# A change to a kernel

A Trainium2 kernel in Tile. Each change is traced through the code before it is run; then its result is given, and at the end why.

## The inputs

From the reference program:

~~~python
D_MODEL = 2048
BATCH = 1
SEQ = 512
DEPTH = 1
HEAD_DIM = 128
CONV_WIDTH = D_MODEL // 2
CONV_GROUPS = CONV_WIDTH // HEAD_DIM
DIL_PAIRS = ((128, 1), (512, 4), (2048, 16))
N_DIL = len(DIL_PAIRS)
HEADS_PER_DIL = (D_MODEL // 2) // HEAD_DIM
N_PAT_HEADS = N_DIL * HEADS_PER_DIL
ATTN_OUT_WIDTH = HEADS_PER_DIL * HEAD_DIM
MIX_WIDTH = CONV_WIDTH + ATTN_OUT_WIDTH
QKV_WIDTH = N_PAT_HEADS * HEAD_DIM
PROJ_WIDTH = 3 * CONV_WIDTH + 3 * QKV_WIDTH
SPLITS = [CONV_WIDTH, 2 * CONV_WIDTH, 3 * CONV_WIDTH,
          3 * CONV_WIDTH + QKV_WIDTH, 3 * CONV_WIDTH + 2 * QKV_WIDTH]
D_FF = 256 * (-(-(8 * D_MODEL) // (3 * 256)))
N_BUCKETS = 32
MAX_DISTANCE = 2048
BLK = 128
LN_EPS = 1e-5
ALPHA = (2 * DEPTH) ** 0.25
BETA = (8 * DEPTH) ** -0.25
kernel_name = "hybrid_conv_dilated_attn_deepnorm_layer"
_drawn_inputs = setup_inputs
def setup_inputs(seed: int = 0) -> dict:
    key = jax.random.key(seed)
    ks = jax.random.split(key, 13)
    f32 = jnp.float32
    col_scale = jnp.concatenate([
        jnp.full((CONV_WIDTH,), BETA, f32),
        jnp.ones((2 * CONV_WIDTH + 2 * QKV_WIDTH,), f32),
        jnp.full((QKV_WIDTH,), BETA, f32)])
    return {
        "x": jax.random.normal(ks[0], (BATCH, SEQ, D_MODEL), f32),
        "w_in": jax.random.normal(ks[1], (DEPTH, D_MODEL, PROJ_WIDTH), f32) * (D_MODEL ** -0.5) * col_scale,
        "conv_mix_w": jax.random.normal(ks[2], (DEPTH, 3, CONV_WIDTH), f32) * (3 ** -0.5),
        "w_out": jax.random.normal(ks[3], (DEPTH, MIX_WIDTH, D_MODEL), f32) * (MIX_WIDTH ** -0.5) * BETA,
        "ln1_g": 1.0 + 0.02 * jax.random.normal(ks[4], (DEPTH, D_MODEL), f32),
        "ln1_b": 0.02 * jax.random.normal(ks[5], (DEPTH, D_MODEL), f32),
        "w_up": jax.random.normal(ks[6], (DEPTH, D_MODEL, 2 * D_FF), f32) * (D_MODEL ** -0.5) * BETA,
        "ffn_conv_w": jax.random.normal(ks[7], (DEPTH, 3, 2 * D_FF), f32) * (3 ** -0.5),
        "ffn_conv_b": 0.02 * jax.random.normal(ks[8], (DEPTH, 2 * D_FF), f32),
        "w_down": jax.random.normal(ks[9], (DEPTH, D_FF, D_MODEL), f32) * (D_FF ** -0.5) * BETA,
        "ln2_g": 1.0 + 0.02 * jax.random.normal(ks[10], (DEPTH, D_MODEL), f32),
        "ln2_b": 0.02 * jax.random.normal(ks[11], (DEPTH, D_MODEL), f32),
        "rel_bias": 0.2 * jax.random.normal(ks[12], (N_BUCKETS, N_PAT_HEADS), f32),
    }
def setup_inputs(seed=0):
    import zlib
    import numpy as np
    out = dict(_drawn_inputs(seed))
    spreads = {}
    factors = {'ln1_g': 7.775,
     'ln1_b': 7.433,
     'ffn_conv_b': 8.0,
     'ln2_g': 8.202,
     'ln2_b': 8.328,
     'rel_bias': 8.0}
    for name, (base, spread) in spreads.items():
        noise = np.random.default_rng([zlib.crc32(name.encode()), seed]).standard_normal(out[name].shape)
        drawn = base * np.exp(spread * noise) if base else spread * noise
        out[name] = __import__('jax').numpy.asarray(drawn.astype(out[name].dtype))
    for name, factor in factors.items():
        out[name] = (out[name] * factor).astype(out[name].dtype)
    return out
~~~

## The kernel

This version passes the check below.

~~~python
import functools
import math
from contextlib import ExitStack
import numpy as np
import concourse.bass as bass
import concourse.tile as tile
from concourse import mybir
from concourse.masks import make_identity
from concourse._compat import with_exitstack
F32 = mybir.dt.float32
F32R = mybir.dt.float32r
AF = mybir.ActivationFunctionType
OP = mybir.AluOpType
AX = mybir.AxisListType
P = 128
D = 2048
S = 512
KT = D // P
NH = 8
NCONV = 8
DFF = 5632
FT = DFF // P
ALPHA = 2.0 ** 0.25
EPS = 1e-5
QSCALE = P ** -0.5
NEG = -3.0e38
BLK = 2048
LA, LB = 383, 255
LTOT = LA + 2 * LB
def _pairs():
    out = []
    for j in range(0, NCONV, 2):
        out += [("u", j, 0), ("c", j, 0), ("b", j, 0)]
    for h in range(0, NH, 2):
        for g in range(3):
            out += [("q", h, g), ("k", h, g), ("v", h, g)]
    return out
def _tile_col(kind, a, g):
    if kind in "ubc":
        return {"u": 0, "b": 8, "c": 16}[kind] + a
    return 24 + {"q": 0, "k": 24, "v": 48}[kind] + g * NH + a
PAIRS = _pairs()
NP1 = len(PAIRS)
UNIT = 1024
NWARM = 6
XS, XL, XF, XR = 4, (0, 0, 1, 4), (1, 2, 3, 6), (7, 9, 11, 12)
HF, HR = 3, (6, 8, 10, 12)
RING = 4
RAWS = 3
PRE1, PRE3 = (1, 5), (1, 5)
PROD = {1: ("A11", "B11", "x1"), 5: ("S1", "T1", "x3"), 6: ("S2", "T2", "x1"), 3: ("S4", "B22", "x3"),
        7: ("S3", "T3", "x1"), 4: ("A22", "T4", "x4"), 2: ("A12", "B21", "x2"),
        "a": ("A11", "B11", "x2"), "b": ("A12", "B21", "x2"), "c": ("A11", "B12", "x3"), "d": ("A12", "B22", "x3"),
        "e": ("S3", "B11", "x4"), "g": ("A22", "B21", "x4"), "f": ("S3", "B12", "x1"), "h": ("A22", "B22", "x1")}
SNAP = {1: ("m", 0), 5: ("m", 1), 7: ("n", 0), 6: ("n", 1)}
MAIN = [1, 5, 6, 3, 7, 4, 2]
LAST = [1, 5, 2, 6, 3, 7, 4]
PLAIN = ["bg", "dh", "e", "f"]
def _plain(seq):
    return isinstance(seq[0], str)
def _banks(q):
    return {"m" if PROD[i][2] in ("x1", "x2") else "n" for i in (q if isinstance(q, str) else [q])}
class Chunks:
    def __init__(self, tiles, j):
        self.tiles, self.j = tiles, j
    def __getitem__(self, at):
        k = at[1]
        if isinstance(k, slice):
            return self.tiles[k.start // 2][:, self.j]
        return self.tiles[k // 2][:, self.j, k % 2]
@with_exitstack
def layer_kernel(ctx: ExitStack, tc: tile.TileContext, xT, x, w_in, w_out, w_up, w_down, cw, fw, lnp, lnc, table,
                 onehot, mask, out):
    nc = tc.nc
    ctx.enter_context(tc.manual_schedule())
    mm = nc.tensor.matmul
    const = ctx.enter_context(tc.tile_pool(name="const", bufs=1))
    wpool = ctx.enter_context(tc.tile_pool(name="wpool", bufs=RING))
    psum = ctx.enter_context(tc.tile_pool(name="psum", bufs=1, space=bass.MemoryType.PSUM))
    dram = ctx.enter_context(tc.tile_pool(name="dram", bufs=1, space=bass.MemoryType.DRAM))
    uid = [0]
    def nm(s):
        uid[0] += 1
        return f"{s}_{uid[0]}"
    def mkpool(stack, name, side="left"):
        return stack.enter_context(tc.tile_pool(name=name, bufs=1, reuse_waits="tile", side=side))
    def bank(i):
        return psum.tile([P, 512], F32, tag=f"bk{i}", name=nm(f"bk{i}"))
    free_banks = list(range(8))
    def get_bank():
        i = free_banks.pop(0)
        return i, bank(i)
    qkv_d = dram.tile([NH, P, 9, S], F32, name="qkv_d")
    yc_d = dram.tile([P, NCONV, S], F32, name="yc_d")
    part_d = dram.tile([4, P, 4, 512], F32, name="part_d")
    n_d = dram.tile([4, P, D], F32, name="n_d")
    act_d = dram.tile([P, FT, S], F32, name="act_d")
    seq_d = dram.tile([3, NH, P, 384], F32, name="seq_d")
    stA_d = dram.tile([NH, S, 2], F32, name="stA_d")
    stB_d = dram.tile([NH, S, 2], F32, name="stB_d")
    ident = const.tile([P, P], F32, name="ident")
    cw_t = const.tile([P, NCONV, 3], F32, name="cw_t")
    fw_t = const.tile([P, 2 * FT, 4], F32, name="fw_t")
    gb_t = const.tile([P, KT, 2], F32, name="gb_t")
    raws, ops, extra = [], [], {}
    st = {"load": 0, "front": 0, "back": 0, "used": 0, "ringed": 0, "freed": 0}
    class Raw:
        def __init__(self, src, cols):
            self.src, self.cols, self.left, self.tile = src, cols, 0, None
            raws.append(self)
    def load_ok():
        n = st["load"]
        return n < len(raws) and (n < RAWS or raws[n - RAWS].left == 0)
    def load_next():
        r = raws[st["load"]]
        r.tile = wpool.tile([P, 2 * UNIT], F32, tag="raw", name=nm("raw"), bufs=RAWS)
        nc.sync.dma_start(r.tile[:, :r.cols], r.src)
        st["load"] += 1
    def tt_tile():
        return wpool.tile([P, UNIT], F32, tag="tt", name=nm("tt"), bufs=3)
    class Op:
        def __init__(self, kind, parts, box=None, ext=0):
            self.kind, self.parts, self.box, self.ext = kind, parts, box, ext
            for r, _ in parts:
                r.left += 1
            ops.append(self)
        def view(self, i):
            r, o = self.parts[i]
            while r.tile is None:
                assert load_ok()
                load_next()
            return r.tile[:, o:o + UNIT]
        def front(self):
            v = [self.view(i) for i in range(len(self.parts))]
            if self.kind[0] == "T":
                self.src = tt_tile()
                prev = v[1] if len(v) > 1 else self.box["T1" if self.kind == "T2" else "T2"]
                nc.vector.tensor_sub(self.src, v[0], prev)
                self.box[self.kind] = self.src
            else:
                self.src = v[0]
            if self.ext:
                self.hi = extra[self.ext].tile([P, UNIT], F32R, name=nm("ehi"))
                self.lo = extra[self.ext].tile([P, UNIT], F32R, name=nm("elo"))
            else:
                self.hi = wpool.tile([P, UNIT], F32R, tag="whi", name=nm("whi"), bufs=RING)
                self.lo = wpool.tile([P, UNIT], F32R, tag="wlo", name=nm("wlo"), bufs=RING)
            nc.scalar.activation(self.hi, self.src, AF.Copy)
        def back(self):
            nc.vector.tensor_sub(self.lo, self.src, self.hi.bitcast(F32))
            for r, _ in self.parts:
                r.left -= 1
    def back_upto(n):
        while st["back"] < n:
            ops[st["back"]].back()
            st["back"] += 1
    def pump(upto=None):
        while upto is None or st["front"] < upto:
            while load_ok():
                load_next()
            i = st["front"]
            if i >= len(ops):
                return
            op = ops[i]
            if (op.ext not in extra) if op.ext else (st["ringed"] - st["freed"] >= RING):
                return
            op.front()
            st["front"] += 1
            if not op.ext:
                st["ringed"] += 1
            back_upto(st["front"] - 1)
    def take():
        i = st["used"]
        if st["front"] <= i:
            pump()
        assert st["front"] > i
        back_upto(i + 1)
        st["used"] += 1
        return ops[i]
    def free(op):
        if not op.ext:
            st["freed"] += 1
        pump()
    def wino_ops(src, p, seq):
        if set(seq) <= {1, 2}:
            for q in seq:
                Op("B", [(Raw(src[p, q - 1][:, :UNIT], UNIT), 0)])
            return
        if _plain(seq):
            rows = {}
            for q in seq:
                i, j = int(PROD[q[0]][1][1]) - 1, int(PROD[q[0]][1][2]) - 1
                if i not in rows:
                    rows[i] = Raw(src[p, i], 2 * UNIT)
                Op("B", [(rows[i], j * UNIT)])
            return
        ra, rb = Raw(src[p, 0], 2 * UNIT), Raw(src[p, 1], 2 * UNIT)
        b11, b12, b21, b22 = (ra, 0), (ra, UNIT), (rb, 0), (rb, UNIT)
        parts = {"B11": [b11], "B21": [b21], "B22": [b22], "T1": [b12, b11], "T2": [b22], "T3": [b12, b22],
                 "T4": [b21]}
        box = {}
        for q in seq:
            k = PROD[q][1]
            Op(k, parts[k], box)
    def tm_ops(src, ext=0):
        r = Raw(src, 2 * UNIT)
        for i in range(2):
            Op("W", [(r, i * UNIT)], None, ext)
    def plan(n, nplain, npre):
        pl, wi = range(nplain), range(nplain, nplain + npre)
        seqs = [(p, [1], True) for p in wi] + [(p, ["a", "c"], True) for p in pl] + [(p, [2], True) for p in wi]
        seqs += [(p, PLAIN, False) for p in pl]
        for p in range(nplain, n):
            seqs.append((p, [q for q in (LAST if p == n - 1 else MAIN) if p >= nplain + npre or q > 2], False))
        return seqs
    plan1, plan3 = plan(NP1, *PRE1), plan(FT, *PRE3)
    for p, seq, _ in plan1:
        wino_ops(w_in, p, seq)
    for c in range(4):
        tm_ops(w_out[0, c])
        tm_ops(w_out[1, c])
    for c in range(4):
        tm_ops(w_out[2, c])
    for c in range(4):
        tm_ops(w_out[3, c], 1 if c < 2 else 0)
    for p, seq, _ in plan3:
        wino_ops(w_up, p, seq)
    NQ = FT // 4
    for q in range(NQ):
        for c in range(4):
            tm_ops(w_down[q, c], 2 if q == NQ - 1 and c < 2 else 0)
    def split(hi, lo, src):
        nc.scalar.activation(hi, src, AF.Copy)
        nc.vector.tensor_sub(lo, src, hi.bitcast(F32))
    pending = []
    def later(n, fn):
        pending.append([n, fn])
    def tick(n=1):
        for e in pending:
            e[0] -= n
        due = [e for e in pending if e[0] <= 0]
        pending[:] = [e for e in pending if e[0] > 0]
        for e in due:
            e[1]()
    def flush():
        while pending:
            tick(100)
    pairb = {}
    def region(p, name):
        rg = pairb.setdefault(p, {})
        b = "m" if name in ("x1", "x2") else "n"
        if b not in rg:
            rg[b + "i"], rg[b] = get_bank()
        return rg[b][:, 256:] if name in ("x1", "x3") else rg[b][:, :256]
    def product(p, q, X, last):
        op = take()
        for q in q if isinstance(q, str) else [q]:
            xn, _, reg = PROD[q]
            xh, xl = X[xn]
            first = not _banks(q) & set(pairb.get(p, {}))
            ps = region(p, reg)
            for k in range(8):
                w = slice(k * P, (k + 1) * P)
                mm(ps, op.hi[:, w], xh[:, k], start=first and k == 0, stop=False, skip_group_check=True)
                mm(ps, op.hi[:, w], xl[:, k], start=False, stop=False, skip_group_check=True)
                mm(ps, op.lo[:, w], xh[:, k], start=False, stop=last and k == 7, skip_group_check=True)
        return op
    kept = {}
    def run_pre(pl, X, keep, hook):
        pre = [(p, q) for p, seq, early in pl if early for q in seq]
        for i, (p, q) in enumerate(pre):
            free(product(p, q, X, False))
            if i == len(pre) - 4:
                for r in sorted({p for p, q in pre if q == "a"}):
                    kept[r] = keep()
                    for j, reg in enumerate(("x2", "x3")):
                        nc.scalar.activation(kept[r][:, j], region(r, reg), AF.Copy)
            hook()
    def run_plain(pl, X, otile, done, hook):
        def finish(p):
            o = otile()
            for i, reg in ((0, "x2"), (2, "x3")):
                nc.scalar.activation(o[:, i], region(p, reg), AF.Copy)
            for i, j, reg in ((1, 0, "x4"), (3, 1, "x1")):
                nc.vector.tensor_add(o[:, i], region(p, reg), kept[p][:, j])
            free_banks.extend((pairb[p]["ni"], pairb[p]["mi"]))
            del pairb[p]
            done(p, o)
        for p, seq, pre in pl:
            if pre or not _plain(seq):
                continue
            for i, q in enumerate(seq):
                op = product(p, q, X, not _banks(q) & set().union(*map(_banks, seq[i + 1:])))
                if i == len(seq) - 1:
                    later(2, functools.partial(finish, p))
                free(op)
                tick()
                hook()
    def run_pairs(pl, X, stile, otile, bands, done, hook=None):
        for p, seq, pre in pl:
            if pre or _plain(seq):
                continue
            sn = {b: stile(b).rearrange("p (a t) -> p a t", a=2) for b in "mn"}
            def snap(q):
                b, i = SNAP[q]
                nc.scalar.activation(sn[b][:, i], region(p, PROD[q][2]), AF.Copy)
            if 1 not in seq:
                snap(1)
            box = {"todo": 2}
            def combine(p, b, sn, box):
                if "o" not in box:
                    box["o"] = otile()
                bands(p, box["o"], b, pairb[p][b], sn[b])
                free_banks.append(pairb[p][b + "i"])
                box["todo"] -= 1
                if box["todo"] == 0:
                    del pairb[p]
                    done(p, box["o"])
            sent = set()
            for i, q in enumerate(seq):
                left = set(seq[i + 1:])
                op = product(p, q, X, not _banks(q) & set().union(*map(_banks, left)))
                if q in SNAP:
                    snap(q)
                for b, need in (("m", {7, 2, 5}), ("n", {3, 4, 6, 7})):
                    if b not in sent and not need & left:
                        sent.add(b)
                        later(2, functools.partial(combine, p, b, sn, box))
                free(op)
                tick()
                if hook:
                    hook(p, q)
    def schedule(at):
        n = [0]
        def hook():
            for fn in at.get(n[0], []):
                fn()
            n[0] += 1
        return hook
    def tm_unit(banks, Y, k0, ts, first, last, op):
        for i in range(2):
            yh, yl = Y[k0 + i]
            w = slice(i * 512, (i + 1) * 512)
            for n, t in enumerate(ts):
                tt = slice(t * P, (t + 1) * P)
                mm(banks[n], yh[:, tt], op.hi[:, w], start=first and i == 0, stop=False)
                mm(banks[n], yh[:, tt], op.lo[:, w], start=False, stop=False)
                mm(banks[n], yl[:, tt], op.hi[:, w], start=False, stop=last and i == 1)
    def tm_use(banks, Y, k0, first, last):
        op = take()
        tm_unit(banks, Y, k0, range(4), first, last, op)
        free(op)
    def put(X, name, ks, src):
        nc.scalar.activation(X[name][0][:, ks], src, AF.Copy)
    def low(X, name, ks, src):
        nc.vector.tensor_sub(X[name][1][:, ks], src, X[name][0][:, ks].bitcast(F32))
    def s_raw(pool, n):
        return [pool.tile([P, 2, 2, 256], F32, tag=f"{n}_{i}", name=nm(n)) for i in range(4)]
    def s_alloc(X, pools):
        for n in ("S2", "S4"):
            tiles = [None] * 4
            X[n] = (Chunks(tiles, 0), Chunks(tiles, 1))
        X["pools"] = pools
    def s_first(X, raw, k):
        ks = slice(k, k + 2)
        a11, a21, a22 = raw["S2"][k // 2][:, 0], raw["S4"][k // 2][:, 0], raw["S4"][k // 2][:, 1]
        s3 = tt_tile().rearrange("p (s t) -> p s t", t=256)[:, :2]
        put(X, "A22", ks, a22)
        nc.vector.tensor_sub(s3, a21, a11)
        put(X, "S3", ks, s3)
        low(X, "A22", ks, a22)
        low(X, "S3", ks, s3)
    def s_rest(X, raw, k):
        ks = slice(k, k + 2)
        (a11, a12), (a21, a22) = ([raw[n][k // 2][:, j] for j in range(2)] for n in ("S2", "S4"))
        v = tt_tile().rearrange("p (s t) -> p s t", t=256)
        w = tt_tile().rearrange("p (s t) -> p s t", t=256)
        s1, s2, s4 = v[:, :2], v[:, 2:], w[:, :2]
        nc.vector.tensor_add(s1, a21, a22)
        put(X, "S1", ks, s1)
        nc.vector.tensor_sub(s2, s1, a11)
        nc.vector.tensor_sub(s4, a12, s2)
        for n in ("S2", "S4"):
            X[n][0].tiles[k // 2] = X["pools"][n].tile([P, 2, 2, 256], F32R, tag=f"{n}_{k // 2}", name=nm(n))
        put(X, "S2", ks, s2)
        put(X, "S4", ks, s4)
        low(X, "S1", ks, s1)
        low(X, "S2", ks, s2)
        low(X, "S4", ks, s4)
    def xtile(pool, n):
        return tuple(pool.tile([P, 8, 256], F32R, tag=n + s, name=nm(n + s)) for s in "hl")
    ph1 = ExitStack()
    xp = mkpool(ph1, "xp")
    X = {n: xtile(xp, n) for n in ("A11", "A12", "S1")}
    raw = {n: s_raw(xp, n) for n in ("S2", "S4")}
    X.update((n, xtile(xp, n)) for n in ("S3", "A22"))
    s_alloc(X, {"S2": xp, "S4": xp})
    tps = ExitStack()
    tp = mkpool(tps, "tp1", "right")
    def x_load(i, k):
        nc.sync.dma_start(raw["S2"][k // 2][:, i], xT[:, i, k:k + 2])
    def x_split(i, k):
        n = ("A11", "A12")[i]
        split(X[n][0][:, k:k + 2], X[n][1][:, k:k + 2], raw["S2"][k // 2][:, i])
    wt = tt_tile()[:, :256 + P]
    nc.vector.memset(wt, 0.0)
    nc.scalar.activation(ident[:, 0:1], wt[:, 0:1], AF.Copy)
    i, b = get_bank()
    for _ in range(NWARM):
        mm(b[:, :256], wt[:, :P], wt[:, P:], start=True, stop=True)
    free_banks.insert(0, i)
    def x2_load(i):
        nc.sync.dma_start(raw["S4"][i], xT[:, 2:4, 2 * i:2 * i + 2])
    x_load(0, 0)
    load_next()
    for k in range(2, 8, 2):
        x_load(0, k)
    load_next()
    load_next()
    x2_load(0)
    x_split(0, 0)
    pump(1)
    back_upto(1)
    for k in range(2, 8, 2):
        x_split(0, k)
    pump()
    todo = {}
    def plan_work(i, fn, *args):
        todo.setdefault(i, []).append(functools.partial(fn, *args))
    for i in range(1, 4):
        plan_work(XL[i], x2_load, i)
    for i in range(4):
        plan_work(2 + i // 2, x_load, 1, 2 * i)
        plan_work(XS + i // 2, x_split, 1, 2 * i)
        plan_work(XF[i], s_first, X, raw, 2 * i)
        plan_work(XR[i], s_rest, X, raw, 2 * i)
    hook = schedule(todo)
    def keep1():
        return tp.tile([P, 2, 256], F32, tag="kp", name=nm("kp"), bufs=PRE1[0])
    run_pre(plan1, X, keep1, hook)
    make_identity(nc, ident)
    nc.sync.dma_start(cw_t, cw)
    nc.sync.dma_start(fw_t, fw)
    nc.sync.dma_start(gb_t, lnc)
    def stile1(b):
        return tp.tile([P, 512], F32, tag="s" + b, name=nm("s" + b), bufs=2)
    def otile1():
        return tp.tile([P, 4, 256], F32, tag="o", name=nm("o"), bufs=3)
    def bias_setup(g=0):
        if g == 0:
            held["tb"] = tp.tile([32, 3 * NH], F32, name="tb")
            nc.gpsimd.dma_start(held["tb"], table)
        a, b = [0, LA, LA + LB, LTOT][g:g + 2]
        v = otile1().rearrange("p a b -> p (a b)")
        oh, mk = v[:32, 0:b - a], v[:NH, 512:512 + b - a]
        nc.gpsimd.dma_start(oh, onehot[:, a:b])
        nc.gpsimd.dma_start(mk, mask[:, a:b])
        def finish():
            i, ps = get_bank()
            mm(ps[:NH, :b - a], held["tb"][:, g * NH:(g + 1) * NH], oh, start=True, stop=True)
            nc.vector.tensor_add(mk, ps[:NH, :b - a], mk)
            free_banks.append(i)
            nc.gpsimd.dma_start(seq_d[g, :, :, :b - a], mk[:, None].to_broadcast([NH, P, b - a]))
            if g < 2:
                later(2, lambda: bias_setup(g + 1))
        later(4, finish)
    def bands(p, o, b, ps, sn):
        dst = o[:, 0::3] if b == "m" else o[:, 1:3]
        nc.vector.tensor_add(dst, ps.rearrange("p (a t) -> p a t", a=2), sn)
    def bands1(p, o, b, ps, sn):
        if PAIRS[p][2] == 0:
            return bands(p, o, b, ps, sn)
        ov = o.rearrange("p a t -> p (a t)").rearrange("p (f r m) -> p f r m", f=2, r=4)
        for i in range(2):
            f, h = (i, i) if b == "m" else (i, 1 - i)
            nc.vector.tensor_add(ov[:, f, :, 64 * h:64 * h + 64],
                                 ps[:, 256 * i:256 * i + 256].rearrange("p (m r) -> p r m", r=4),
                                 sn[:, i].rearrange("p (m r) -> p r m", r=4))
    held = {}
    def taps(dst, src, w):
        for sh in (1, 2):
            nc.vector.scalar_tensor_tensor(dst[:, sh:], src[:, :S - sh], w[:, 2 - sh:3 - sh], dst[:, sh:],
                                           op0=OP.mult, op1=OP.add)
    def done1(p, o):
        kind, a, g = PAIRS[p]
        o = o.rearrange("p (f h) t -> p f (h t)", f=2)
        if kind == "u":
            held["u"] = o
        elif kind == "c":
            nc.vector.tensor_mul(o, o, held["u"])
            cc = held["u"]
            for f in range(2):
                nc.scalar.activation(cc[:, f], o[:, f], AF.Copy, scale=cw_t[:, a + f, 2:3])
                later(1 + f, functools.partial(taps, cc[:, f], o[:, f], cw_t[:, a + f]))
            held["c"] = cc
        elif kind == "b":
            nc.vector.tensor_mul(o, o, held["c"])
            nc.gpsimd.dma_start(yc_d[:, a:a + 2], o)
            if a == NCONV - 2:
                bias_setup()
        else:
            slot = 6 + g if kind == "v" else 2 * g + (kind == "k")
            nc.gpsimd.dma_start(qkv_d[a:a + 2, :, slot, :].rearrange("h p t -> p h t"), o)
    run_plain(plan1, X, otile1, done1, hook)
    run_pairs(plan1, X, stile1, otile1, bands1, done1)
    ph1.close()
    ybs, yas, ycs, ats = ExitStack(), ExitStack(), ExitStack(), ExitStack()
    at = mkpool(ats, "at")
    H = {}
    def a_load(h, eng):
        d = H[h] = {}
        d["qk"] = at.tile([P, 6, S], F32, tag="qk", name=nm("qk"), bufs=2)
        d["ba"] = at.tile([P, 384], F32, tag="ba", name=nm("ba"))
        d["bb"] = at.tile([P, 256], F32, tag="bb", name=nm("bb"))
        eng.dma_start(d["qk"], qkv_d[h, :, 0:6, :])
        def toep(g, off, n):
            s = seq_d[g, h]
            return bass.AP(tensor=s.tensor, offset=s.offset + off, ap=[[383, P], [1, n]])
        eng.dma_start(d["ba"][:, 0:P], toep(0, 255, P))
        eng.dma_start(d["ba"][:, P:], toep(0, 127, 256))
        eng.dma_start(d["bb"][:, :P], toep(1, 127, P))
        eng.dma_start(d["bb"][:, P:], toep(2, 127, P))
    def a_loadv(h, eng):
        H[h]["v"] = at.tile([P, 3, S], F32, tag="v", name=nm("v"))
        eng.dma_start(H[h]["v"], qkv_d[h, :, 6:9, :])
    def yc_load(q):
        r = at.tile([P, 4, S], F32, tag="pt", name=nm("ycr"))
        (nc.sync if q else nc.gpsimd).dma_start(r, yc_d[:, 4 * q:4 * q + 4])
        return r
    a_load(0, nc.gpsimd)
    ycr = [yc_load(0)]
    flush()
    tps.close()
    yap = mkpool(yas, "yap", "right")
    ya = [yap.tile([P, 2, S], F32R, tag=f"S2_{i}", name=nm("ya")) for i in range(4)]
    ybp = mkpool(ybs, "ybp", "right")
    yb = ybp.tile([P, 2, 4, S], F32R, name="yb")
    ycp = mkpool(ycs, "ycp", "right")
    yc = [ycp.tile([P, 4, S], F32R, name=nm("yc")) for _ in range(4)]
    Y = []
    for hi, lo in ((yc[0], yc[1]), (yc[2], yc[3])):
        Y += [(hi[:, i], lo[:, i]) for i in range(4)]
    Y += [(ya[i][:, 0], ya[i][:, 1]) for i in range(4)] + [(yb[:, 0, i], yb[:, 1, i]) for i in range(4)]
    def a_scores(h):
        d = H[h]
        qk, ba, bb = d["qk"], d["ba"], d["bb"]
        SA = d["SA"] = at.tile([P, 4, 256], F32, tag="SA", name=nm("SA"), bufs=2)
        SB = d["SB"] = at.tile([P, 4, 256], F32, tag="SB", name=nm("SB"), bufs=2)
        sx = d["st"] = at.tile([P, 2, 8, 2], F32, tag="st", name=nm("st"), bufs=2)
        for pr in range(2):
            ps = bank(4 + pr)
            for i in range(2):
                n = 2 * pr + i
                lo = 0 if n else P
                mm(ps[:, i * 256 + lo:(i + 1) * 256], qk[:, 0, n * P:(n + 1) * P],
                   qk[:, 1, (n - 1) * P + lo:(n + 1) * P], start=True, stop=True)
            if pr == 0:
                nc.vector.scalar_tensor_tensor(SA[:, 0:2].rearrange("p a b -> p (a b)")[:, P:], ps[:, P:], QSCALE,
                                               ba, op0=OP.mult, op1=OP.add)
            else:
                nc.vector.scalar_tensor_tensor(
                    SA[:, 2:4], ps.rearrange("p (a b) -> p a b", a=2), QSCALE,
                    ba[:, None, P:].to_broadcast([P, 2, 256]), op0=OP.mult, op1=OP.add)
        for pr in range(2):
            ps = bank(6 + pr)
            for i in range(2):
                r = 2 * pr + i
                rs = slice(r * P, (r + 1) * P)
                for g in range(2):
                    o = i * 256 + g * P
                    mm(ps[:, o:o + P], qk[:, 2 + 2 * g, rs], qk[:, 3 + 2 * g, rs], start=True, stop=True)
            nc.vector.scalar_tensor_tensor(
                SB[:, 2 * pr:2 * pr + 2], ps.rearrange("p (a b) -> p a b", a=2), QSCALE,
                bb[:, None, :].to_broadcast([P, 2, 256]), op0=OP.mult, op1=OP.add)
        nc.vector.tensor_reduce(sx[:, 0, 0:1, 0], SA[:, 0, P:], axis=AX.X, op=OP.max, negate=True)
        nc.vector.tensor_reduce(sx[:, 0, 1:4, 0], SA[:, 1:], axis=AX.X, op=OP.max, negate=True)
        nc.vector.tensor_reduce(sx[:, 0, 4:8, 0], SB, axis=AX.X, op=OP.max, negate=True)
        for n in range(4):
            lo = 0 if n else P
            nc.scalar.activation(SA[:, n, lo:], SA[:, n, lo:], AF.Exp, bias=sx[:, 0, n, 0:1],
                                 accum_out=sx[:, 0, n, 1:2])
        for n in range(4):
            nc.scalar.activation(SB[:, n], SB[:, n], AF.Exp, bias=sx[:, 0, 4 + n, 0:1],
                                 accum_out=sx[:, 0, 4 + n, 1:2])
        with nc.allow_non_contiguous_dma(reason="softmax statistics"):
            nc.gpsimd.dma_start(stA_d[h].rearrange("(n i) s -> i n s", n=4), sx[:, 0, 0:4, :])
            nc.gpsimd.dma_start(stB_d[h].rearrange("(m r) s -> m r s", r=4), sx[:, 0, 4:8, :])
            nc.gpsimd.dma_start(sx[:, 1, 0:4, :], stB_d[h].rearrange("(n i) s -> i n s", n=4))
            nc.gpsimd.dma_start(sx[:, 1, 4:8, :], stA_d[h].rearrange("(m r) s -> m r s", r=4))
    def a_norm(h):
        d = H[h]
        sx = d["st"]
        w = at.tile([P, 8, 8], F32, tag="sw", name=nm("sw"), bufs=2)
        nmx, dd, ez, zz, f = w[:, 0], w[:, 1:3], w[:, 3:5], w[:, 5], w[:, 6]
        nc.vector.tensor_tensor(nmx, sx[:, 0, :, 0], sx[:, 1, :, 0], op=OP.min)
        for i in range(2):
            nc.vector.tensor_sub(dd[:, i], nmx, sx[:, i, :, 0])
        nc.scalar.activation(dd, dd, AF.Exp)
        nc.vector.tensor_mul(ez, dd, sx[:, :, :, 1])
        nc.vector.tensor_add(zz, ez[:, 0], ez[:, 1])
        nc.vector.reciprocal(zz, zz)
        nc.vector.tensor_mul(f, dd[:, 0], zz)
        for n in range(4):
            lo = 0 if n else P
            nc.vector.tensor_scalar(d["SA"][:, n, lo:], d["SA"][:, n, lo:], f[:, n:n + 1], None, op0=OP.mult)
        for n in range(4):
            nc.vector.tensor_scalar(d["SB"][:, n], d["SB"][:, n], f[:, 4 + n:5 + n], None, op0=OP.mult)
    def a_tr(h):
        d = H[h]
        pt = d["pt"] = at.tile([P, 16, P], F32, tag="pt", name=nm("pt"))
        vt = d["vt"] = at.tile([P, 12, P], F32, tag="vt", name=nm("vt"))
        for g in range(3):
            ps = bank(4 + g)
            for i in range(4):
                nc.tensor.transpose(ps[:, i * P:(i + 1) * P], d["v"][:, g, i * P:(i + 1) * P], ident)
            nc.scalar.activation(vt[:, 4 * g:4 * g + 4].rearrange("p a b -> p (a b)"), ps, AF.Copy)
        for q in range(4):
            ps = bank(4 + (3 + q) % 4)
            src = d["SA"] if q < 2 else d["SB"]
            lo = P if q == 0 else 0
            for i in range(lo // P, 4):
                n, s = 2 * (q % 2) + i // 2, (i % 2) * P
                nc.tensor.transpose(ps[:, i * P:(i + 1) * P], src[:, n, s:s + P], ident)
            dst = pt[:, 4 * q:4 * q + 4].rearrange("p a b -> p (a b)")
            if q % 2 == 0:
                nc.scalar.activation(dst[:, lo:], ps[:, lo:], AF.Copy)
            else:
                nc.vector.tensor_copy(dst, ps)
    def a_pv(h):
        d = H[h]
        pt, vt = d["pt"], d["vt"]
        pa, pb = bank(4), bank(5)
        for n in range(4):
            o = slice(n * P, (n + 1) * P)
            if n:
                mm(pa[:, o], vt[:, n - 1], pt[:, 2 * n], start=True, stop=False)
            mm(pa[:, o], vt[:, n], pt[:, 2 * n + 1], start=(n == 0), stop=True)
        for r in range(4):
            o = slice(r * P, (r + 1) * P)
            mm(pb[:, o], vt[:, 4 + r], pt[:, 8 + 2 * r], start=True, stop=False)
            mm(pb[:, o], vt[:, 8 + r], pt[:, 9 + 2 * r], start=False, stop=True)
        sa = at.tile([P, S], F32, tag="sa", name=nm("sa"))
        nc.scalar.activation(sa, pa, AF.Copy)
        nc.vector.tensor_add(sa.rearrange("p (m r) -> p m r", r=4), pb.rearrange("p (r m) -> p m r", r=4),
                             sa.rearrange("p (m r) -> p m r", r=4))
        split(Y[NCONV + h][0], Y[NCONV + h][1], sa)
    xv = x.rearrange("(t p) d -> t p d", p=P)
    fl = {"n": 0, "banks": None}
    def fill():
        n = fl["n"]
        c, u = divmod(n, 4)
        fl["n"] += 1
        if u == 0:
            fl["banks"] = [bank(t) for t in range(4)]
        banks = fl["banks"]
        if n >= 16:
            tm_use(banks, Y, NCONV + 2 * u, u == 0, u == 1)
            return
        if u == 0:
            for t in range(4):
                fl[t] = at.tile([P, 512], F32, tag="xc", name=nm("xc"), bufs=4)
                nc.gpsimd.dma_start(fl[t], xv[t, :, c * 512:(c + 1) * 512])
        tm_use(banks, Y, 2 * u, u == 0, u == 3)
    def partial_out():
        n = fl["n"]
        if n % 4 or n > 16:
            return
        for t in range(4):
            nc.vector.scalar_tensor_tensor(fl[t], fl[t], ALPHA, fl["banks"][t], op0=OP.mult, op1=OP.add)
            nc.gpsimd.dma_start(part_d[t, :, n // 4 - 1], fl[t])
    def yc_split(q):
        for i in range(2):
            ks = slice(2 * i, 2 * i + 2)
            split(yc[2 * q][:, ks], yc[2 * q + 1][:, ks], ycr[q][:, ks])
    yc_split(0)
    for s in range(NH + 2):
        if s < NH:
            a_scores(s)
        if s + 1 < NH:
            a_load(s + 1, nc.sync)
        if s == 0:
            ycr.append(yc_load(1))
        if s < NH or s > NH:
            fill()
        if 0 < s <= NH:
            a_norm(s - 1)
        if s > 1:
            a_pv(s - 2)
        if s <= NH:
            fill()
        if s == 0:
            yc_split(1)
        if 0 < s <= NH:
            a_tr(s - 1)
            if s % 2:
                partial_out()
        if s < NH:
            a_loadv(s, nc.sync)
    banks = fl["banks"]
    ats.close()
    ycs.close()
    a1s, chs, zas, zbs, exs = (ExitStack() for _ in range(5))
    a1p = mkpool(a1s, "a1p")
    A1h = a1p.tile([P, 2, 8, 256], F32R, tag="h", name="A1h")
    A1l = a1p.tile([P, 2, 8, 256], F32R, tag="l", name="A1l")
    chp = mkpool(chs, "chp")
    zbp = mkpool(zbs, "zbp")
    zap = mkpool(zas, "zap")
    def otile3():
        return chp.tile([P, 4, 256], F32, tag="o", name=nm("o"), bufs=2)
    def keep3():
        return stile3().rearrange("p (a t) -> p a t", a=2)
    def stile3(b=None):
        return zbp.tile([P, 512], F32, tag="z", name=nm("z"), bufs=8)
    def ztile(t):
        return stile3() if t >= 2 else zap.tile([P, 512], F32, tag="z", name=nm("z"), bufs=8)
    z = [[ztile(t) for c in range(4)] for t in range(4)]
    for c in range(4):
        for t in range(4):
            nc.gpsimd.dma_start(z[t][c], part_d[t, :, c])
    extra[1] = mkpool(exs, "ex1", "right")
    bst = const.tile([P, 4, 4, 6], F32, name="bst")
    lst = const.tile([P, 4, 8], F32, name="lst")
    eps_t = lst[:, 0, 7:8]
    nc.vector.memset(eps_t, EPS)
    def ln_stats(t, fill=()):
        w = lst[:, t]
        v, sd, r, a = w[:, 2:3], w[:, 3:4], w[:, 4:5], w[:, 5:6]
        steps = [lambda: nc.vector.reciprocal(r, sd),
                 lambda: nc.vector.scalar_tensor_tensor(a, r, v, r, op0=OP.mult, op1=OP.mult),
                 lambda: nc.vector.tensor_scalar(a, a, -0.5, 1.5, op0=OP.mult, op1=OP.add),
                 lambda: nc.vector.tensor_mul(r, r, a)]
        nc.vector.bn_aggr(w[:, 0:2], bst[:, t])
        nc.scalar.activation(sd, w[:, 1:2], AF.Sqrt, bias=eps_t)
        nc.vector.tensor_scalar(v, w[:, 1:2], EPS, None, op0=OP.add)
        for i, step in enumerate(steps):
            if fill:
                fill[i]()
            step()
    def ln_norm(t):
        w = lst[:, t]
        nc.vector.scalar_tensor_tensor(w[:, 6:7], w[:, 0:1], -1.0, w[:, 4:5], op0=OP.mult, op1=OP.mult)
        for c in (0, 2, 1, 3):
            nc.scalar.activation(z[t][c], z[t][c], AF.Identity, bias=w[:, 6:7], scale=w[:, 4:5])
    free_banks[:] = [4, 5, 6, 7]
    def z_add(t, c, ps, stats):
        nc.vector.tensor_add(z[t][c], z[t][c], ps)
        if stats:
            nc.vector.bn_stats(bst[:, t, c], z[t][c])
    ids = [0, 1, 2, 3]
    for c in range(4):
        if c:
            got = [get_bank() for _ in range(4)]
            ids, banks = [i for i, _ in got], [b for _, b in got]
            tm_use(banks, Y, NCONV, True, False)
            tm_use(banks, Y, NCONV + 2, False, True)
        for t in range(4):
            z_add(t, c, banks[t], False)
        free_banks.extend(ids)
    def tail_group(Yq, mid, done, late):
        us = [take() for _ in range(8)]
        for t in range(4):
            for j, c in enumerate((2, 3, 0, 1) if t == 3 else range(4)):
                i, b = get_bank()
                for q in range(2):
                    tm_unit([b], Yq, 2 * q, [t], q == 0, q == 1, us[2 * c + q])
                nc.vector.tensor_add(z[t][c], z[t][c], b)
                free_banks.append(i)
                mid(t, j, 0)
                nc.vector.bn_stats(bst[:, t, c], z[t][c])
                mid(t, j, 1)
                if t == 3:
                    for q in range(2):
                        free(us[2 * c + q])
                    if j == 0 and late:
                        done(2)
            if t != 2 or not late:
                done(t)
    def tr_k(k, half, dst):
        i, ps = get_bank()
        for a in range(2):
            for u in range(2):
                kk = k + 8 * a
                nc.tensor.transpose(ps[:, (2 * a + u) * P:(2 * a + u + 1) * P],
                                    z[2 * half + u][kk // 4][:, kk % 4 * P:(kk % 4 + 1) * P], ident)
        for a in range(2):
            kk = k + 8 * a
            nc.scalar.activation(dst[k // 2][:, a, k % 2], ps[:, a * 256:(a + 1) * 256], AF.Identity,
                                 bias=gb_t[:, kk, 1:2], scale=gb_t[:, kk, 0:1])
        free_banks.append(i)
    def ln1(t):
        ln_stats(t)
        ln_norm(t)
        for c in range(4):
            nc.gpsimd.dma_start(n_d[t, :, c * 512:(c + 1) * 512], z[t][c])
    raw = {"S2": s_raw(yap, "S2")}
    def half1(t, c, when):
        n = 4 * t + c - 8
        if when == 0 or not 0 <= n < 4:
            return
        for k in (2 * n, 2 * n + 1):
            tr_k(k, 0, raw["S2"])
        ks = slice(2 * n, 2 * n + 2)
        split(A1h[:, :, ks], A1l[:, :, ks], raw["S2"][n])
    tail_group(Y[12:], half1, ln1, True)
    exs.close()
    ybs.close()
    zas.close()
    xrs = ExitStack()
    xrp = mkpool(xrs, "xrp", "right")
    raw["S4"] = s_raw(xrp, "S4")
    X = {n: xtile(xrp, n) for n in ("A22", "S1")}
    s_alloc(X, {"S2": yap, "S4": xrp})
    s3p = mkpool(zas, "s3p")
    X["S3"] = xtile(s3p, "S3")
    X["A11"], X["A12"] = (A1h[:, 0], A1l[:, 0]), (A1h[:, 1], A1l[:, 1])
    todo = {}
    for i in range(4):
        plan_work(HF + 2 * i, tr_k, 2 * i, 1, raw["S4"])
        plan_work(HF + 2 * i + 1, tr_k, 2 * i + 1, 1, raw["S4"])
        plan_work(HF + 2 * i + 1, s_first, X, raw, 2 * i)
        plan_work(HR[i], s_rest, X, raw, 2 * i)
    hook = schedule(todo)
    run_pre(plan3, X, keep3, hook)
    YG, act = {}, {}
    def act_load(q, pool, tag, eng):
        act[q] = pool.tile([P, 4, S], F32, tag=tag, name=nm("ar"))
        eng.dma_start(act[q], act_d[:, 4 * q:4 * q + 4, :])
    def act_split(q, ah, al):
        for i in range(2):
            ks = slice(2 * i, 2 * i + 2)
            split(ah[:, ks], al[:, ks], act[q][:, ks])
        YG[q] = [(ah[:, i], al[:, i]) for i in range(4)]
    def act_first(p, q):
        if p < FT - 1:
            return
        if q == 2:
            act_load(0, xrp, "S1h", nc.gpsimd)
            act_load(1, xrp, "S1l", nc.gpsimd)
            for s in "hl":
                act[s] = a1p.tile([P, 2, 4, S], F32R, tag=s, name=nm("A" + s))
        if q in (6, 3):
            n = (6, 3).index(q)
            act_split(n, act["h"][:, n], act["l"][:, n])
    def done3(j, o):
        o = o.rearrange("p (f h) t -> p f (h t)", f=2)
        cv = [stile3() for _ in range(2)]
        for f in range(2):
            ft = j + f * FT
            nc.scalar.activation(cv[f], o[:, f], AF.Identity, bias=fw_t[:, ft, 3:4], scale=fw_t[:, ft, 2:3])
        def gate():
            taps(cv[1], o[:, 1], fw_t[:, j + FT])
            nc.scalar.activation(cv[1], cv[1], AF.Silu)
        def mul():
            nc.vector.tensor_mul(cv[0], cv[0], cv[1])
            nc.gpsimd.dma_start(act_d[:, j, :], cv[0])
        later(1, gate)
        later(2, lambda: taps(cv[0], o[:, 0], fw_t[:, j]))
        later(3, mul)
    run_plain(plan3, X, otile3, done3, hook)
    run_pairs(plan3, X, stile3, otile3, bands, done3, act_first)
    xrs.close()
    yas.close()
    ds, es, gs = ExitStack(), ExitStack(), ExitStack()
    zp = mkpool(ds, "zp", "right")
    z = [[zp.tile([P, 512], F32, name=nm("zz")) for c in range(4)] for t in range(4)]
    ids = {}
    def down_unit(q, c):
        got = [get_bank() for _ in range(4)]
        for i in range(2):
            tm_use([b for _, b in got], YG[q], 2 * i, i == 0, i == 1)
            tick()
        for t in range(4):
            if q == 0:
                nc.scalar.activation(z[t][c], got[t][1], AF.Copy)
            else:
                z_add(t, c, got[t][1], False)
            free_banks.append(got[t][0])
    down_unit(0, 0)
    flush()
    zas.close()
    zbs.close()
    chs.close()
    dp = mkpool(ds, "dp")
    act["ah2"] = dp.tile([P, 4, S], F32R, name="ah2")
    act["al2"] = dp.tile([P, 4, S], F32R, name="al2")
    gp = mkpool(ds, "gp")
    np_ = mkpool(gs, "np")
    gb = {}
    def load_gb(r):
        for i in range(2):
            gb[i] = gp.tile([P, D], F32, tag=f"gb{i}", name=nm("gb"))
            nc.sync.dma_start(gb[i], lnp[r + i:r + i + 1, :].to_broadcast([P, D]))
    def residual(t, c):
        cs = slice(c * 512, (c + 1) * 512)
        r = np_.tile([P, 512], F32, tag="n", name=nm("n"), bufs=4)
        nc.gpsimd.dma_start(r, n_d[t, :, cs])
        def add():
            nc.vector.tensor_mul(r, r, gb[0][:, cs])
            nc.vector.tensor_add(r, r, gb[1][:, cs])
            nc.vector.scalar_tensor_tensor(z[t][c], r, ALPHA, z[t][c], op0=OP.mult, op1=OP.add)
        later(3, add)
    for q in range(NQ - 1):
        for c in range(4):
            if q + c == 0:
                continue
            down_unit(q, c)
            if c == 1 and q + 2 < NQ:
                if q == 0:
                    load_gb(0)
                b = (q + 2) % 3
                act_load(q + 2, dp, "ar", nc.sync)
                if b == 2:
                    act_split(q + 2, act["ah2"], act["al2"])
                else:
                    act_split(q + 2, act["h"][:, b], act["l"][:, b])
            if 1 <= q <= 4:
                residual(q - 1, c)
        if q == 5:
            flush()
            gs.close()
            extra[2] = mkpool(es, "ex2")
            load_gb(2)
    ov = out.rearrange("(t p) d -> t p d", p=P)
    def affine(t, c, i):
        cs = slice(c * 512, (c + 1) * 512)
        w = lst[:, t]
        if i == 0:
            nc.vector.scalar_tensor_tensor(z[t][c], z[t][c], w[:, 0:1], gb[0][:, cs], op0=OP.subtract, op1=OP.mult)
        else:
            nc.vector.scalar_tensor_tensor(z[t][c], z[t][c], w[:, 4:5], gb[1][:, cs], op0=OP.mult, op1=OP.add)
            nc.sync.dma_start(ov[t, :, cs], z[t][c])
    def between(t, j, when):
        if 0 < t < 3:
            affine(t - 1, j, when)
    def ln2(t):
        if t < 2:
            return ln_stats(t)
        ln_stats(t, [functools.partial(affine, t, c, 0) for c in range(4)])
        for c in range(4):
            affine(t, c, 1)
    tail_group(YG[NQ - 1], between, ln2, False)
    es.close()
    ds.close()
    a1s.close()
N_BUCKETS = 32
MAX_DISTANCE = 2048
def _bucket(dist):
    max_exact = N_BUCKETS // 2
    n = np.maximum(dist, 1).astype(np.float32)
    large = max_exact + (np.log(n / max_exact) / math.log(MAX_DISTANCE / max_exact)
                         * (N_BUCKETS - max_exact)).astype(np.int32)
    large = np.minimum(large, N_BUCKETS - 1)
    return np.where(dist < max_exact, dist, large).astype(np.int32)
def _bias_constants():
    oh = np.zeros((N_BUCKETS, LTOT), np.float32)
    mk = np.zeros((NH, LTOT), np.float32)
    offs = [0, LA, LA + LB]
    for g in range(3):
        n = LA if g == 0 else LB
        steps = (255 if g == 0 else 127) - np.arange(n)
        if g == 0:
            ok, dist = (steps >= 0) & (steps <= 128), steps
        elif g == 1:
            ok, dist = steps >= 0, 4 * steps
        else:
            ok, dist = (steps >= 0) & (steps % 4 == 0), 4 * steps
        bk = _bucket(np.maximum(dist, 0))
        for j in range(n):
            if ok[j]:
                oh[bk[j], offs[g] + j] = 1.0
            else:
                mk[:, offs[g] + j] = NEG
    return oh, mk
_INS = ["xT", "x", "w_in", "w_out", "w_up", "w_down", "cw", "fw", "lnp", "lnc", "table", "onehot", "mask"]
def kernel(x, w_in, conv_mix_w, w_out, ln1_g, ln1_b, w_up, ffn_conv_w, ffn_conv_b, w_down, ln2_g, ln2_b, rel_bias):
    import concourse.bacc as bacc
    from concourse.bass_utils import run_bass_kernel_spmd
    c = np.ascontiguousarray
    a = {}
    x2 = np.asarray(x)[0]
    a["x"] = c(x2)
    a["xT"] = c(x2.T.reshape(2, 8, P, 2, 256).transpose(2, 3, 0, 1, 4).reshape(P, 4, 8, 256))
    wi = np.asarray(w_in)[0].reshape(2, 8, P, 96, P)
    cols = np.array([_tile_col(k, h + f, g) for k, h, g in PAIRS for f in range(2)])
    wi = wi[:, :, :, cols, :].reshape(2, 8, P, 48, 2, P)
    a["w_in"] = c(wi.transpose(3, 0, 2, 4, 1, 5).reshape(48, 2, P, BLK))
    wo = np.asarray(w_out)[0].reshape(4, 4, P, 4, 512)
    a["w_out"] = c(wo.transpose(0, 3, 2, 1, 4).reshape(4, 4, P, BLK))
    wu = np.asarray(w_up)[0].reshape(2, 8, P, 2, FT, P)
    a["w_up"] = c(wu.transpose(4, 0, 2, 3, 1, 5).reshape(FT, 2, P, BLK))
    wd = np.asarray(w_down)[0].reshape(11, 4, P, 4, 512)
    a["w_down"] = c(wd.transpose(0, 3, 2, 1, 4).reshape(11, 4, P, BLK))
    a["cw"] = c(np.asarray(conv_mix_w)[0].reshape(3, NCONV, P).transpose(2, 1, 0))
    fwb = np.concatenate([np.asarray(ffn_conv_w)[0], np.asarray(ffn_conv_b)], axis=0)
    a["fw"] = c(fwb.reshape(4, 2 * FT, P).transpose(2, 1, 0))
    a["lnp"] = c(np.concatenate([np.asarray(v) for v in (ln1_g, ln1_b, ln2_g, ln2_b)], axis=0))
    lc = np.concatenate([np.asarray(ln1_g), np.asarray(ln1_b)], axis=0)
    a["lnc"] = c(lc.reshape(2, KT, P).transpose(2, 1, 0))
    a["table"] = c(np.asarray(rel_bias))
    a["onehot"], a["mask"] = _bias_constants()
    nc = bacc.Bacc("TRN2", target_bir_lowering=False, num_devices=1)
    arrays, args = {}, []
    for name in _INS:
        v = a[name]
        arrays[f"in_{name}_dram"] = v
        args.append(nc.dram_tensor(f"in_{name}_dram", v.shape, mybir.dt.from_np(v.dtype), kind="ExternalInput").ap())
    args.append(nc.dram_tensor("out_0_dram", (S, D), F32, kind="ExternalOutput").ap())
    with tile.TileContext(nc) as tc:
        layer_kernel(tc, *args)
    r = run_bass_kernel_spmd(nc, [arrays], core_ids=[0])
    return r.results[0]["out_0_dram"].reshape(1, S, D)
~~~

## The check

Each version is built for the chip and then run in the instruction-level simulator with its race detector on. The run must end, and the outputs must be finite and agree with the reference within bounds. A version can fail by a data race, a semaphore race, a deadlock, NaN or inf, wrong values, a read of memory that it has not written, or a refusal by the build. The simulator fills memory that was never written with NaN and refuses most reads of bytes that still belong to an earlier tile. Tile gives a tile its slot at its first write; tiles of one tag take their slots in the order in which the code first writes them, while other ready work may be reordered; a deadlock over slots is found when the kernel is built. The race detector takes semaphore waits and drains, with what follows from them, as order. Queue order serves between TensorE's matmuls and transposes, except in the row-tile case below; on another engine it does not order a compute instruction's write after an earlier compute instruction's read, whatever the distance. It also counts as data races, when nothing orders them, two engines on one PSUM bank and 32-partition quadrant, reads included; two matmuls from different row tiles of one tiling mode into one bank and quadrant; and two Pool instructions in which different Q7 cores both read or both write the same 16 partitions, the cores being counted from each operand's start partition. A wait on an engine's compute instruction covers its earlier compute instructions. Most reads of SBUF or PSUM bytes last written under another tensor's name are refused, padding included.

## Change 1, to the kernel above

~~~diff
--- before.py
+++ after.py
@@ -47,7 +47,7 @@
 HF, HR = 3, (6, 8, 10, 12)
 RING = 4
 RAWS = 3
-PRE1, PRE3 = (1, 5), (1, 5)
+PRE1, PRE3 = (1, 4), (1, 4)
 PROD = {1: ("A11", "B11", "x1"), 5: ("S1", "T1", "x3"), 6: ("S2", "T2", "x1"), 3: ("S4", "B22", "x3"),
         7: ("S3", "T3", "x1"), 4: ("A22", "T4", "x4"), 2: ("A12", "B21", "x2"),
         "a": ("A11", "B11", "x2"), "b": ("A12", "B21", "x2"), "c": ("A11", "B12", "x3"), "d": ("A12", "B22", "x3"),
~~~

### Trace

1. The diff has one hunk. `PRE1, PRE3 = (1, 5), (1, 5)` becomes `(1, 4), (1, 4)`. Both plans get `npre` 4 instead of 5. This touches the op lists of w_in and w_up, the early PSUM banks, the raw/whi/wlo/tt tags, and the position of every hook-numbered task. No new names appear; `bufs=PRE1[0]` stays 1.

2. New op numbering from `plan`: `wi = range(1, 5)` gives product 1 for pairs 1..4 as ops 0..3, then "a","c" of pair 0 as ops 4,5, then product 2 for pairs 1..4 as ops 6..9. PLAIN follows: "bg" op 10, "dh" 11, "e" 12, "f" 13. Pair 1 starts at op 14 with `[5,6,3,7,4]`. Formerly "bg" was op 12 and pair 1 began at op 16. Hook n runs after product n in both `run_pre` and `run_plain`, so every hook number now falls two products later relative to "bg".

3. Banks. Early pairs 1..4 hold one m bank each and pair 0 holds two, 6 of 8 (7 before). Pair 1's product 5 takes a n bank before `finish(0)` runs at the next tick; two banks are free. In phase 3 `tr_k` takes one bank and returns it, so two free banks suffice. No shortage.

4. The kept copy: `i == len(pre) - 4` is now i = 6. Products "a" and "c" are ops 4 and 5, so both regions are complete in program order. "c" opened the n bank and "a" the m bank, each with its own start. Closed.

5. Do phase 1 operands exist in time? A12 is loaded at hooks 2,3 and split at hooks 4,5 (`XS + i // 2`); its first reader is op 6, product 2. A22 and S3 come from `s_first` at XF = 1,2,3,6; first readers are "bg" at op 10 and "e" at op 12. S1, S2, S4 come at XR = 7,9,11,12; first reader is op 14. All are written before they are read.

6. The tt tag, bufs 3, with `s_rest` now among T ops. After `free` of op n, ops through n+4 are fronted. T1 (op 14) is fronted before hook 10 and T2 (op 15) before hook 11. T2 stays live until T4 (op 18), which reads `self.box["T2"]`. Hook 11 takes v and w, the two remaining slots, since T1's back ran with T2's front. Hook 12 takes v and w again; could they collide with T2? Under strict rotation v would need T2's slot. The old code had T1, v, w, then T2 reading T1, which strict rotation would also break, so slots must come from whichever are free. Hook 11's v and w are fully read before hook 12 by earlier DVE and ACT work. No cycle appears, given that allocation.

7. Phase 3 hooks: `plan_work(HF + 2 * i + 1, s_first, X, raw, 2 * i)` with HF = 3 puts `s_first` for k = 0,2,4,6 at hooks 4,6,8,10. `tr_k` for k = 0..7 runs at hooks 3..10. `s_rest` runs at 6,8,10,12, before op 14, so run_pairs is served.

8. Is A22 complete when "bg" runs? "g" is `("A22", "B21", "x4")`, and `product` reads `xh[:, k]` and `xl[:, k]` for k 0..7. "bg" is now op 10: `op = product(...)`, then `free`, `tick`, `hook()`. Hook 9 has run by then, so A22 chunks 0..5 are written. Chunks 6 and 7 are written only by `s_first(X, raw, 6)` in hook 10, after op 10's matmuls. In the old numbering "bg" was op 12, two products after that hook. Nothing else writes those chunks: in phase 3 `X = {n: xtile(xrp, n) for n in ("A22", "S1")}` makes new tiles and only `put`/`low` in `s_first` fill A22.

9. Does a wait rescue this? Dependencies follow the order written, and `tc.manual_schedule()` is entered. The later write is a write after a read, so the matmul of "g" at k = 6 goes first. Its bytes lie in xrp, opened on the right after ex1 and ybp closed there: unwritten or last written under another tile's name. "h" at op 11 comes after hook 10 and is fine, as are S3 readers "e" and "f". A12 is `A1h[:, 1]`, finished in `half1`.

10. Weighing: phase 1 holds. The first and certain fault is in phase 3: "g" of pair 0 reads A22 chunks 6 and 7 before any write, on every schedule. The simulator should refuse that read or meet it as unwritten memory, ahead of any NaN in the output. No deadlock or earlier race was found. Forecast: a read of memory not yet written.

Verdict before the run: it reads memory that it has not written, or goes out of bounds (chance of passing: 3 in 100).

### Result

The version read memory that it had not written, or went out of bounds.

~~~text
RuntimeError: Attempt to read data for sbuf tensor A22h_1641_13295 (id: 1396) accessed memory that's potentially conflicting with
  - elo_1575_12744 (line 144, id: 1362)
~~~

## Trying a fix

Step 8 found it, and step 9 the bytes: `A22h_1641_13295` (id 1396) is phase 3's A22 high tile, and `elo_1575_12744` (line 144, id 1362) the closed ex1 tile under its unwritten part. `HF` must drop by one, putting the last `s_first` in hook 9.

~~~diff
--- before.py
+++ after.py
@@ -45,5 +45,5 @@
 NWARM = 6
 XS, XL, XF, XR = 4, (0, 0, 1, 4), (1, 2, 3, 6), (7, 9, 11, 12)
-HF, HR = 3, (6, 8, 10, 12)
+HF, HR = 2, (6, 8, 10, 12)
 RING = 4
 RAWS = 3
~~~

With `HF` 2, `tr_k` runs at hooks 2 to 9 and `s_first` at 3, 5, 7 and 9, so all of A22 is written before op 10. Each `s_rest` still follows its `s_first`. Two banks stay free for `tr_k`, and no tt tile of `s_first` now meets T1. The kept copy at product 6 now follows `tr_k` of k = 3. What remains is a hidden fault later in phase 3, which the first run never reached. Chance of passing: 90 in 100.

The patched version passed the check.

The patched version passed; it was not run on a chip. It cures the fault: `s_first` for k = 6 runs in hook 9, so the writes to A22 precede op 10 in program order. Both parts of `PRE1, PRE3 = (1, 4), (1, 4)` stay. What it gives up is one early product ahead of the first `tr_k` of phase 3. "Two banks stay free" gives the lowest count; more are free at the earlier hooks. The other operands that hooks write, in both phases, are still complete before their first readers.

## Why change 1 failed

The check's rule decides the case: most reads of bytes last written under another tensor's name are refused, and this matmul's read of A22 is one of them. No wait can help, because the missing writes stand after the read in program order.

Before the change, 5 + 2 + 5 = 12 early products put "bg" at op 12, after hook 10. On a chip (not run) the failing code would multiply leftover bytes into x4, and the output would be wrong.

The trace in hindsight. The forecast of the trace was right. Steps 8 and 9 decided it and hold: step 8 for the order of op 10 and hook 10, step 9 for the bytes in `xrp`. Step 6 left slot choice for the tt tag to an assumption ("given that allocation"); the failing version was built and ran into phase 3, and the patched version passed, so no deadlock over those slots arose.

To carry over. When a change shortens a list of products whose position numbers trigger other work, recount, for each operand, the hook of its last chunk against the op of its first reader, remembering that the hook runs after the product of the same number.
